# Multi-branch transformer forward pass with attention, Fourier and convolution mixing, and experts

A Trainium2 kernel in raw Bass, and a series of changes to it. Each change is traced through the code, then its result is given.

The kernel records every instruction as an `Op` on one of five engine queues; each `Op` names earlier ops that it waits on, and `finish` turns these into semaphore counts, one semaphore per lane. Weights stream by DMA through a ring of twelve SBUF slots, and `Cut` splits each slot that it loads into a high and a low F32R part, so that `mm3` forms a product from three matmuls in PSUM. Many activations and temporaries live in one `arena`, which `arena_r` overlays as F32R, and phases reuse it after `q.fence()`, which makes each compute engine's next op wait for the last op of every compute engine. Attention units, modulation strips and other generators are interleaved step by step by `weave`. The same-engine wait on the previous op is the `chain` argument; with `chain=False` only the listed waits and those of a pending fence hold.

## The inputs

The reference program's inputs, by name, type and shape:

~~~text
x: float32 [1, 256, 1024]
c: float32 [1, 1024]
positions: int32 [1, 256]
ada_w: float32 [2, 2, 1024, 3072]
ada_b: float32 [2, 2, 3072]
mix_norm_g: float32 [2, 1024]
ffn_norm_g: float32 [2, 1024]
fc_w_in: float32 [1, 1024, 1536]
conv_w: float32 [1, 31, 512]
conv_b: float32 [1, 512]
conv_ln_g: float32 [1, 512]
conv_ln_b: float32 [1, 512]
fc_w_out: float32 [1, 1024, 1024]
attn_w_qkv: float32 [1, 1024, 1536]
attn_sink: float32 [1, 16]
attn_w_out: float32 [1, 1024, 1024]
router_w: float32 [2, 1024, 16]
router_b: float32 [2, 16]
moe_w_gate: float32 [2, 16, 1024, 1024]
moe_w_up: float32 [2, 16, 1024, 1024]
moe_w_down: float32 [2, 16, 1024, 1024]
final_norm_g: float32 [1024]
ffn1_norm_2: float32 [2, 1024]
ffn1_wi_2: float32 [2, 1024, 5632]
ffn1_wo_2: float32 [2, 2816, 1024]
mix_norm_2: float32 [2, 1024]
w_in_2: float32 [2, 1024, 6328]
mla_q_norm_2: float32 [2, 256]
mla_w_uq_2: float32 [2, 256, 768]
mla_kv_norm_2: float32 [2, 128]
mla_w_ukv_2: float32 [2, 128, 1024]
mla_qk_gain_q_2: float32 [2, 96]
mla_qk_gain_k_2: float32 [2, 96]
nsa_q_gain_2: float32 [2, 64]
nsa_k_gain_2: float32 [2, 64]
cmp_pos_k_2: float32 [2, 32, 64]
cmp_pos_v_2: float32 [2, 32, 64]
cmp_wk1_2: float32 [2, 2048, 128]
cmp_wk2_2: float32 [2, 128, 64]
cmp_wv1_2: float32 [2, 2048, 128]
cmp_wv2_2: float32 [2, 128, 64]
proj_sb_2: float32 [2, 512, 1024]
proj_mla_2: float32 [2, 512, 1024]
proj_nsa_2: float32 [2, 512, 1024]
w_out_2: float32 [2, 1024, 1024]
ffn2_norm_2: float32 [2, 1024]
ffn2_wi_2: float32 [2, 1024, 5632]
ffn2_wo_2: float32 [2, 2816, 1024]
~~~

## The kernel

This version passes the check below. Parts that the changes do not touch are left out, as marked.

~~~python
import math
import numpy as np
import concourse.bass as bass
from concourse import mybir
from concourse.alu_op_type import AluOpType as ALU
F32 = mybir.dt.float32
I32 = mybir.dt.int32
F32R = mybir.dt.float32r
ACT = mybir.ActivationFunctionType
AX = mybir.AxisListType
P = 128
S = 256
TT = S // P
D = 1024
KT = D // P
EPS = 1e-6
NEG = -1e30
N_EXP, CAP = 16, 32
GRP = P // CAP
N_GRP = N_EXP // GRP
D_FF = 2816
FT = D_FF // P
CONV_K, CONV_CH = 31, 512
PAD = CONV_K // 2
HD = 64
CMP_N = (S - 32) // 16 + 1
C_SBQ, C_SBK, C_SBV, C_CQ, C_CKV, C_KR = 0, 512, 1024, 1536, 1792, 1920
C_NQ, C_CK, C_CV, C_SK, C_SV, C_WK, C_WV, C_GATE, C_MERGE = 1952, 2464, 2592, 2720, 2848, 2976, 3104, 3232, 3256
SLOT = 2048
N_SLOT = 12
STEPS_A = (1, 1, 3)
STEPS_B = (1, 1, 2)
STEPS_C = 1
class Loop:
    def __init__(self, trips, parent):
        self.trips, self.parent = trips, parent
        self.items, self.base, self.per, self.i = [], {}, {}, None
class Op:
    def __init__(self, engine, emit, waits, loop, lane=None):
        self.engine, self.emit, self.waits, self.loop = engine, emit, waits, loop
        self.lane = lane or engine
        self.step = 16 if lane else 1
        self.signals = bool(lane)
        self.at = 0
class Prev:
    def __init__(self, op):
        self.op = op
class Queues:
    def __init__(self, nc):
        self.nc = nc
        self.engines = {"pe": nc.tensor, "act": nc.scalar, "dve": nc.vector, "pool": nc.gpsimd, "sp": nc.sync}
        self.top = Loop(1, None)
        self.cur = self.top
        self.last = {}
        self.pending = {}
        self.sems = {}
    def add(self, engine, emit, after=(), chain=False, lane=None):
        waits = [w for w in after if w is not None]
        if chain and self.last.get(engine):
            waits.append(self.last[engine])
        waits += self.pending.pop(engine, [])
        op = Op(engine, emit, waits, self.cur, lane)
# ... lines 63 to 66 left out
    def pe(self, emit, after=()):
        return self.add("pe", emit, after)
    def act(self, emit, after=(), chain=True):
        return self.add("act", emit, after, chain)
    def dve(self, emit, after=(), chain=True):
        return self.add("dve", emit, after, chain)
    def pool(self, emit, after=(), chain=True):
        return self.add("pool", emit, after, chain)
    def dma(self, lane, out, in_, after=(), engine="sp"):
        e = self.engines[engine]
        return self.add(engine, lambda: e.dma_start(out(), in_()), after, lane=lane)
    def fence(self):
        for e in ("pe", "act", "dve", "pool"):
            self.pending[e] = [op for n, op in self.last.items() if n != "sp"]
    def loop(self, trips):
        return _Body(self, trips)
    def finish(self):
        def mark(node):
            for it in node.items:
                if type(it) is Loop:
                    mark(it)
                else:
                    for w in it.waits:
                        (w.op if type(w) is Prev else w).signals = True
        def count(node):
            n = {}
            for it in node.items:
                if type(it) is Loop:
                    it.base = dict(n)
                    count(it)
                    for lane, c in it.per.items():
                        n[lane] = n.get(lane, 0) + c * it.trips
                elif it.signals:
                    n[it.lane] = n.get(it.lane, 0) + it.step
                    it.at = n[it.lane]
            node.per = n
        mark(self.top)
        count(self.top)
        for lane in self.top.per:
            self.sems[lane] = self.nc.alloc_semaphore("s_" + lane)
        for name in self.engines:
            self.put_out(name, self.top, {}, ())
# ... lines 109 to 153 left out
    def has(self, name, node):
        return any(self.has(name, it) if type(it) is Loop else it.engine == name for it in node.items)
class _Body:
    def __init__(self, q, trips):
        self.q, self.trips = q, trips
# ... lines 159 to 164 left out
    def __exit__(self, *_):
        self.q.cur = self.node.parent
class Slot:
    def __init__(self, ap, lane):
        self.ap, self.lane = ap, lane
        self.freed = []
        self.held = False
        self.first = None
class Ring:
    def __init__(self, q, tensor):
        self.q = q
        self.slots = [Slot(tensor[:, n, :], f"w{n}") for n in range(N_SLOT)]
        self.n, self.limit = 0, N_SLOT
    def load(self, *pieces):
        while self.slots[self.n].held:
            self.n = (self.n + 1) % self.limit
        slot = self.slots[self.n]
        slot.held = True
        self.n = (self.n + 1) % self.limit
        after, tok = list(slot.freed), None
        for view, src in pieces:
            tok = self.q.dma(slot.lane, lambda view=view: view(slot.ap), src, after)
            if after is not None and self.q.cur is not self.q.top and slot.first is None:
                slot.first = tok
            after = []
        return slot, tok
    def free(self, slot, op):
        if op.engine == "pe":
            op.lane = "freed"
        slot.freed = [op]
        slot.held = False
    def enter(self):
        self.start = self.n
        for s in self.slots:
            s.first = None
    def leave(self):
        assert self.n == self.start
        for s in self.slots:
            s.first.waits.append(Prev(s.freed[0]))
            s.first = None
    def lend(self, n):
        self.limit = N_SLOT - n
        self.n %= self.limit
    def take_back(self):
        for s in self.slots[self.limit:]:
            s.freed = [self.q.last[e] for e in ("pe", "act", "dve")]
        self.limit = N_SLOT
def _rope(pos, n, theta=10000.0):
    inv = np.exp(np.float32(-math.log(theta)) * np.arange(n, dtype=np.float32) * np.float32(2.0 / (2 * n))).astype(np.float32)
    ang = pos.astype(np.float32)[:, None] * inv[None, :]
    return np.cos(ang).astype(np.float32), np.sin(ang).astype(np.float32)
def _tiles(a):
    t = a.shape[0] // P
    return a.reshape(t, P, -1).transpose(1, 0, 2).reshape(P, -1)
# ... lines 219 to 259 left out
COLS = [("c", 8), ("mix_norm_g", 16), ("ffn_norm_g", 16), ("ada_b", 96), ("conv_w", 124), ("conv_b", 4),
        ("conv_ln_g", 4), ("conv_ln_b", 4), ("ffn1_norm_2", 16), ("mix_norm_2", 16), ("ffn2_norm_2", 16),
        ("mla_q_norm_2", 4), ("mla_kv_norm_2", 2), ("cmp_pos_k_2", 64), ("cmp_pos_v_2", 64)]
ROWS = [("attn_sink", 16), ("router_b", 32), ("mla_qk_gain_q_2", 192), ("mla_qk_gain_k_2", 192),
        ("nsa_q_gain_2", 128), ("nsa_k_gain_2", 128)]
def _offsets(parts):
    out, at = {}, 0
    for name, n in parts:
        out[name] = (at, n)
        at += n
    return out, at
# ... lines 271 to 284 left out
def pack_rows(x):
    return np.ascontiguousarray(np.concatenate([np.asarray(x[n]).reshape(1, k) for n, k in ROWS], 1))
def build(nc, A, consts, n_col, n_row, dbg=None):
    q = Queues(nc)
    pe, act, dve, pool = q.pe, q.act, q.dve, q.pool
    T, V, C, G = nc.tensor, nc.vector, nc.scalar, nc.gpsimd
    def sb(name, *shape, dt=F32):
        return nc.alloc_sbuf_tensor(name, [P, *shape], dt)
# ... lines 293 to 316 left out
    ARENA = 15076
    arena_at = -(-nc.sbuf_base // 32) * 32
    arena = sb("arena", ARENA)
    psum = nc.alloc_psum_tensor("psum", [P, 8, 512], F32)
    def K(name):
        a, n = off[name]
        return const_sb[:, a:a + n]
    def col(name, a=0, n=None):
        o, full = col_off[name]
        return col_sb[:, o + a:o + a + (n or full - a)]
    def row(name, a=0, n=None):
        o, full = row_off[name]
        return row_sb[:, o + a:o + a + (n or full - a)]
    LENT = 6
    arena_r = nc.alloc_sbuf_tensor_at("arena_r", [P, ARENA], F32R, offset=arena_at)
    hT_r = nc.alloc_sbuf_tensor_at("hT_r", [P, TT, D], F32R, offset=hT_at)
    lent_r = nc.alloc_sbuf_tensor_at("lent_r", [P, LENT * SLOT], F32R, offset=ring_at + (N_SLOT - LENT) * SLOT * 4)
    def shaped(v, shape):
        names = "abcd"[:len(shape)]
        if len(shape) == 1:
            return v
        return v.rearrange(f"p ({' '.join(names)}) -> p {' '.join(names)}", **dict(zip(names, shape[:-1])))
    top, lent = [0], [0]
    def take(*shape, rounded=False):
        a, n = top[0], int(np.prod(shape))
        top[0] += n
        assert top[0] <= ARENA, ("arena", top[0])
        return shaped((arena_r if rounded else arena)[:, a:a + n], shape)
    def borrow(*shape, rounded=False):
        a, n = lent[0], int(np.prod(shape))
        lent[0] += n
# ... lines 348 to 353 left out
    def mm(out, lhsT, rhs, start, stop, after=(), **kw):
        return pe(lambda: T.matmul(out, lhsT, rhs, start=start, stop=stop, **kw), after)
    def tp(out, in_, after=()):
        k = in_.shape[0]
        return pe(lambda: T.transpose(out, in_, ident[0:k, 0:k]), after)
    def tt(out, a, b, op, after=(), **kw):
        return dve(lambda: V.tensor_tensor(out, a, b, op), after, **kw)
    def ts(out, a, s1, s2=None, op0=ALU.mult, op1=None, after=(), **kw):
        if op1 is None:
            return dve(lambda: V.tensor_scalar(out, a, s1, None, op0), after, **kw)
        return dve(lambda: V.tensor_scalar(out, a, s1, s2, op0, op1), after, **kw)
    def stt(out, a, s, b, op0, op1, after=(), **kw):
        return dve(lambda: V.scalar_tensor_tensor(out, a, s, b, op0, op1), after, **kw)
    def cp(out, a, after=(), **kw):
        return dve(lambda: V.tensor_copy(out, a), after, **kw)
    def red(out, a, op, after=(), **kw):
        return dve(lambda: V.tensor_reduce(out, a, AX.X, op), after, **kw)
    def af(out, a, f, after=(), chain=True, **kw):
        return act(lambda: C.activation(out, a, f, **kw), after, chain)
    def wide(ap, n):
        return ap.unsqueeze(1).broadcast_to([ap.shape[0], n, ap.shape[1]])
    def deep(ap, n):
        return ap.unsqueeze(2).broadcast_to([ap.shape[0], ap.shape[1], n])
    q.dma("in", lambda: const_sb[:, :], lambda: A["consts"])
# ... lines 378 to 384 left out
    def rsqrt_mean(out, sums, n):
        ts(out, sums, 1.0 / n, EPS, ALU.mult, ALU.add)
        af(out, out, ACT.Sqrt, [q.last["dve"]])
        return dve(lambda: V.reciprocal(out, out), [q.last["act"]])
    def normalise():
# ... lines 390 to 396 left out
        return [af(xn[:, 0, :], x[:, 0, :], ACT.Copy, [r], scale=stat[:, 4:5]),
                ts(xn[:, 1, :], x[:, 1, :], stat[:, 5:6])]
    def to_hT(done, scale, shift=None, parts=None, whole=True):
        src, dst = xn, hT
        freed = {}
        for k in range(KT):
            b = k % 4
            for t in range(TT):
                m = tp(psum[:, b, t * P:(t + 1) * P], src[:, t, k * P:(k + 1) * P], [done[t], freed.get(b)])
            s1 = scale[:, k:k + 1]
            if parts:
                if shift is not None:
                    a = af(dst[:, k, :], psum[:, b, 0:S], ACT.Identity, [m], chain=False, scale=s1, bias=shift[:, k:k + 1])
                    freed[b] = a
                    split(parts[0][:, k, :], parts[1][:, k, :], dst[:, k, :], [a])
                    continue
                a = af(parts[0][:, k, :], psum[:, b, 0:S], ACT.Copy, [m], chain=False, scale=s1)
                if whole:
                    ts(dst[:, k, :], psum[:, b, 0:S], s1, after=[a], chain=False)
                freed[b] = stt(parts[1][:, k, :], psum[:, b, 0:S], s1, parts[0][:, k, :].bitcast(F32), ALU.mult,
                               ALU.subtract, [a], chain=False)
            elif k % 2:
                kw = {"bias": shift[:, k:k + 1]} if shift is not None else {}
                f = ACT.Identity
                freed[b] = af(dst[:, k, :], psum[:, b, 0:S], f, [m, *done], chain=False, scale=s1, **kw)
            elif shift is not None:
                freed[b] = ts(dst[:, k, :], psum[:, b, 0:S], s1, shift[:, k:k + 1], ALU.mult, ALU.add, [m], chain=False)
            else:
                freed[b] = ts(dst[:, k, :], psum[:, b, 0:S], s1, after=[m], chain=False)
        return [q.last["dve"], q.last["act"]]
    def split(high, low, src, after=()):
        a = af(high, src, ACT.Copy, after, chain=False)
        return tt(low, src, high.bitcast(F32), ALU.subtract, [a], chain=False)
    def mm3(out, lhsT, rhs, start, stop, after=()):
        mm(out, lhsT[0], rhs[0], start, False, after)
        mm(out, lhsT[0], rhs[1], False, False)
        return mm(out, lhsT[1], rhs[0], False, stop)
    class Cut:
        def __init__(self, room):
            self.bufs = [(room(SLOT, rounded=True), room(SLOT, rounded=True)) for _ in range(2)]
            self.read = [None, None]
            self.ready = [None, None]
            self.n = 0
        def load(self, *pieces):
            b = self.n % 2
            self.n += 1
            slot, tok = ring.load(*pieces)
            done = split(*self.bufs[b], slot.ap, [tok, self.read[b]])
            ring.free(slot, done)
            self.ready[b] = [done, done]
            return b
# ... lines 448 to 453 left out
        def other_half(self):
            slot, tok = self.begun
            high, low = self.bufs[0]
            half = slice(SLOT // 2, SLOT)
            done = split(high[:, half], low[:, half], slot.ap[:, half], [tok])
            ring.free(slot, done)
            self.ready[0].append(done)
            return 0
        def part(self, b, at, n):
            return tuple(v[:, at:at + n] for v in self.bufs[b])
        def wait(self, b, at, n):
            return self.ready[b][(at + n - 1) // (SLOT // 2)]
    def in_turn(cut, pieces, begun=False):
        nxt = cut.other_half() if begun else cut.load(*pieces[0])
        for n in range(len(pieces)):
            cur, nxt = nxt, cut.load(*pieces[n + 1]) if n + 1 < len(pieces) else None
            yield cur
    def rows_piece_product(cut, buf, high, low, k0, kt, banks, after=()):
        ks = (k0, k0 + 1)
        order = [(k, b) for k in ks for b in range(4)] if k0 + 2 < kt else [(k, b) for b in range(4) for k in ks]
        ms = {}
        for k, b in order:
            tok_t = slice(b // 2 * P, (b // 2 + 1) * P)
            at = (k - k0) * D + (b % 2) * 512
            ms[b] = mm3(psum[:, banks[b], :], (high[:, k, tok_t], low[:, k, tok_t]), cut.part(buf, at, 512),
                        k == 0, k == kt - 1, [cut.wait(buf, at, 512), *after])
        cut.read[buf] = ms[3]
        return ms
    def rows_product(cut, pieces, high, low, banks, after=()):
        for n, buf in enumerate(in_turn(cut, pieces)):
            ms = rows_piece_product(cut, buf, high, low, 2 * n, 2 * len(pieces), banks, after)
        return ms
    def modulation(layer, which, part, banks, keep=None):
        w = A["ada_w"][layer, which]
        evac = {}
        for n in range(6):
            b = banks[n % 2]
            for half in range(2):
                slot, tok = ring.load((lambda s: s.rearrange("p (k n) -> p k n", k=4),
                                       lambda w=w, n=n, half=half: w[half * 512:(half + 1) * 512, n * 512:(n + 1) * 512]
                                       .rearrange("(k p) n -> p k n", p=P)))
                for k in range(4):
                    m = mm(psum[32 * k:32 * k + 32, b, :], cond[:, half * 4 + k, :],
                           slot.ap[:, k * 512:(k + 1) * 512], half == 0, half == 1,
                           [tok, cond_ready, evac.get(b)], tile_position=(0, 32 * k))
                ring.free(slot, m)
                yield
            evac[b] = af(part[:, n, :], psum[:, b, :], ACT.Copy, [m], chain=False)
        done = q.last["act"]
        flat = part.rearrange("p a b -> p (a b)")
        bias = A["ada_b"][layer, which:which + 1]
        slot, tok = ring.load((lambda s: s[0:1, 0:2 * D], lambda: bias[:, 0:2 * D]),
                              (lambda s: s[32:33, 0:D], lambda: bias[:, 2 * D:3 * D]))
        one = K("pick")
        n_col, at_bias = 16, slot
        if keep is not None:
            n_col = 24
            more, more_tok = ring.load((lambda s: s[0:1, 0:D], lambda: bias[:, 2 * D:3 * D]))
        for k in range(n_col):
            if k == 16:
                at_bias, tok = more, more_tok
            mm(psum[:, banks[0], k:k + 1], flat[:, k * P:(k + 1) * P], one[:, 0:1], True, False, [done])
            m = mm(psum[:, banks[0], k:k + 1], at_bias.ap[0:1, (k % 16) * P:(k % 16 + 1) * P], one[0:1, 0:1],
                   False, True, [tok])
            if k % 8 == 7:
                yield
        if keep is not None:
            af(keep[:, :], psum[:, banks[0], 0:24], ACT.Copy, [m], chain=False)
            ring.free(slot, m)
            ring.free(more, m)
            return
        af(mods[which][:, :], psum[:, banks[0], 0:16], ACT.Copy, [m], chain=False)
        yield
        for n in range(2):
            half = slice(n * 512, (n + 1) * 512)
            mm(psum[:, banks[1], :], one, part[:, 4 + n, :], True, False, [q.last["act"]])
            m = mm(psum[:, banks[1], :], one[32:33, :], slot.ap[32:33, half], False, True)
            af(gates_b[which][:, half], psum[:, banks[1], :], ACT.Copy, [m], chain=False)
        ring.free(slot, m)
    def spread(gate, columns, tmp, banks):
        c = cp(tmp, deep(columns, P))
        for k in range(KT):
            m = mm(psum[:, banks[k // 4], (k % 4) * P:(k % 4 + 1) * P], tmp[:, k, :], ident, True, True, [c])
        for n in range(2):
            af(gate[:, n * 512:(n + 1) * 512], psum[:, banks[n], :], ACT.Copy, [m], chain=False)
    def modulated(layer, which, norm_name, parts=None, first=None, mod_cols=None):
# ... lines 540 to 545 left out
        return to_hT(done, gain_col, mod_cols, parts)
    def add_gated(banks, ms, which):
        for t in range(TT):
            for n in range(2):
                half = slice(n * 512, (n + 1) * 512)
                r = tt(xn[:, t, half], psum[:, banks[t * 2 + n], :], gates_b[which][:, half], ALU.mult,
                       [ms[t * 2 + n]], chain=False)
            tt(x[:, t, :], x[:, t, :], xn[:, t, :], ALU.add)
        return r
    def rows_piece(w, k0, nk, width=D):
        return (lambda s: s[:, 0:nk * width].rearrange("p (k n) -> p k n", k=nk),
                lambda: w[k0 * P:(k0 + nk) * P, :].rearrange("(k p) n -> p k n", p=P))
    def cols_chunk(w, c0, n, nk=KT, at=0):
        return (lambda s: s[:, at:at + nk * n].rearrange("p (k n) -> p k n", k=nk),
                lambda: w[:, c0:c0 + n].rearrange("(k p) n -> p k n", p=P))
    def experts(layer, background):
        xg = take(N_GRP + 1, KT, P)
        y = take(D)
        xn_high = shaped(arena_r[:, top[0]:top[0] + TT * D], (TT, D))
        xn_low = hT_r[:, :, :]
        stage = take(KT, P)
        hid = take(D)
        hidT = take(KT, P)
        gated = hid
        slotT, work, work2, affT = (y[:, n * S:(n + 1) * S] for n in range(4))
        aff = take(TT, N_EXP)
        at = top[0]
        sel = take(TT, N_EXP, CAP)
        sel_r = shaped(arena_r[:, at:top[0]], (TT, N_EXP, CAP))
        ret = take(N_GRP + 1, S)
        ret_now = take(S)
        slot_tok = take(TT, N_EXP)
        slot, tok = ring.load((lambda s: s[:, 0:KT * N_EXP].rearrange("p (k n) -> p k n", k=KT),
                               lambda: A["router_w"][layer].rearrange("(k p) n -> p k n", p=P)))
        for t in range(TT):
            for k in range(KT):
                m = mm(psum[:, 0, t * 16:t * 16 + 16], hT[:, k, t * P:(t + 1) * P],
                       slot.ap[:, k * 16:(k + 1) * 16], k == 0, k == KT - 1, [tok])
        ring.free(slot, m)
        tt(aff, psum[:, 0, 0:32].rearrange("p (t e) -> p t e", t=TT), wide(row("router_b", layer * 16, 16), TT),
           ALU.add, [m])
        red(stat[:, 8:10], aff, ALU.max)
        tt(aff, aff, deep(stat[:, 8:10], N_EXP), ALU.subtract)
        af(aff, aff, ACT.Exp, [q.last["dve"]])
        for t in range(TT):
            next(background, None)
# ... lines 592 to 622 left out
        for k in range(KT):
# ... lines 624 to 628 left out
            out = xg[:, 0:N_GRP, k, :]
            src = psum[:, b, :].rearrange("p (g c) -> p g c", g=N_GRP)
            if k % 2:
                freed[b] = af(out, src, ACT.Identity, [m, sel_ready], chain=False, scale=gain_col[:, k:k + 1],
                              bias=mods[1][:, k:k + 1])
            else:
                freed[b] = ts(out, src, gain_col[:, k:k + 1], mods[1][:, k:k + 1], ALU.mult, ALU.add, [m], chain=False)
        gathered = [q.last["act"], q.last["dve"]]
        pool(lambda: G.memset(xg[:, N_GRP], 0.0))
        pool(lambda: G.memset(ret[:, N_GRP], 0.0))
        gathered_m = m
        for t in range(TT):
            tt(sel[:, t], sel_r[:, t].bitcast(F32), deep(aff[:, t, :], CAP), ALU.mult, [gathered_m])
        sel_gated = q.last["dve"]
        for g in range(N_GRP):
            for t in range(TT):
                m = tp(psum[:, 4 + g // 2, (g % 2) * S + t * P:(g % 2) * S + (t + 1) * P],
                       flat[:, t, g * P:(g + 1) * P], [sel_gated])
        for h in range(2):
            cp(ret[:, 2 * h:2 * h + 2, :], psum[:, 4 + h, :].rearrange("p (g s) -> p g s", g=2), [m])
        cp(ret_now, ret[:, 0, :])
        run(background)
        cp(stage, xg[:, 0], gathered)
        q.fence()
# ... lines 653 to 655 left out
        with q.loop(N_GRP) as L:
            staged = None
            def matrix(w, lhs, banks, after):
                for kp in range(KT // 2):
                    got = [ring.load((lambda s: s.rearrange("p (k n) -> p k n", k=2),
# ... lines 661 to 703 left out
        q.fence()
    def run(steps):
        for _ in steps:
            pass
    def weave(background, steps, *streams):
        streams = list(streams)
        while streams:
            for st in list(streams):
                for _ in range(st[1]):
                    if next(st[0], streams) is streams:
                        streams.remove(st)
                        break
                for _ in range(steps):
                    next(background, None)
    def attention(units, room, score_banks=((0, 1), (2, 3)), turn_banks=(4, 5), out_bank=6):
        bufs = [(room(4, S), room(2, 4, P), room(32)) for _ in range(2)]
        state, turned = {}, {}
        def front(u, n):
            E, _, st = bufs[n % 2]
            nk = u["keys"]
            w = nk * P
            old, before = state.get(n - 2), state.get(n - len(score_banks))
            for j, h in enumerate(u["heads"]):
                b = score_banks[n % len(score_banks)][j % 2]
                m = mm(psum[:, b, (j // 2) * S:(j // 2) * S + w], u["q"](h)[:, u["t"] * P:(u["t"] + 1) * P],
                       u["k"](h)[:, 0:w], True, True, [before["read"] if before else None])
            b = score_banks[n % len(score_banks)][0]
            ps = psum[:, b:b + 2, :].rearrange("p b (j k) -> p (b j) k", j=2)[:, :, 0:w]
            Ew = E[:, :, 0:w]
            r = stt(Ew, ps, u["scale"], wide(u["mask"], 4), ALU.mult, ALU.add, [m, old["tr"] if old else None])
            mx = red(st[:, 0:4], Ew, ALU.max)
            if u.get("sink") is not None:
                sink = even_odd(u["sink"])
                tt(halves(st[:, 0:4]), halves(st[:, 0:4]), sink, ALU.max)
                tt(halves(st[:, 12:16]), sink, halves(st[:, 0:4]), ALU.subtract)
            ng = ts(st[:, 4:8], st[:, 0:4], -1.0)
            if u.get("sink") is not None:
                af(st[:, 12:16], st[:, 12:16], ACT.Exp, [ng])
            for j in range(4):
                e = af(E[:, j, 0:w], E[:, j, 0:w], ACT.Exp, [ng], chain=False, bias=st[:, 4 + j:5 + j],
                       accum_out=st[:, 8 + j:9 + j])
            state[n] = {"read": r, "exp": e}
        def back(u, n):
            E, PT, st = bufs[n % 2]
            nk = u["keys"]
            w = nk * P
            me = state[n]
            old = state.get(n - 2)
            e = me["exp"]
            if u.get("sink") is not None:
                tt(st[:, 8:12], st[:, 8:12], st[:, 12:16], ALU.add, [e])
            dve(lambda: V.reciprocal(st[:, 16:20], st[:, 8:12]), [e])
            if u.get("gate") is not None:
                tt(halves(st[:, 16:20]), halves(st[:, 16:20]), even_odd(u["gate"]), ALU.mult)
            nm = tt(E[:, :, 0:w], E[:, :, 0:w], deep(st[:, 16:20], w), ALU.mult)
            prev = state.get(n - 1)
            me["evac"] = []
            for kt in range(nk):
                b = turn_banks[kt % len(turn_banks)]
                for j in range(4):
                    me["tr"] = tp(psum[:, b, j * P:(j + 1) * P], E[:, (j % 2) * 2 + j // 2, kt * P:(kt + 1) * P],
                                  [nm, turned.get(b)])
                turned[b] = af(PT[:, kt, :, :], psum[:, b, :].rearrange("p (j c) -> p j c", j=4), ACT.Copy,
                               [me["tr"], old["pv"] if old else None], chain=False)
                me["evac"].append(turned[b])
            ob = out_bank
            for j, h in enumerate(u["heads"]):
                for kt in range(nk):
                    o = 64 * (j % 2)
                    m = mm(psum[o:o + 64, ob, (j // 2) * P:(j // 2 + 1) * P], u["v"](h, kt), PT[:, kt, j, :],
                           kt == 0, kt == nk - 1, [*me["evac"], prev["done"] if prev else None])
            me["pv"] = m
            src = psum[:, ob, 0:2 * P].rearrange("p (a c) -> p a c", a=2)
            dst = u["out"]
            if u.get("add"):
                me["done"] = tt(dst, dst, src, ALU.add, [m])
            else:
                me["done"] = cp(dst, src, [m])
        for n, u in enumerate(units):
            front(u, n)
            yield
            if n:
                back(units[n - 1], n - 1)
                yield
        back(units[-1], len(units) - 1)
    def even_odd(v):
        return v.rearrange("p (a b) -> p b a", b=2)
    def halves(v):
        return v.rearrange("p (b a) -> p b a", b=2)
    def head_norm(v, heads, width, gain, sums, tmp):
        v4 = v.rearrange("p t (h d) -> p t h d", d=width)
# ... lines 795 to 815 left out
    def fourier_conv(cut, parts):
# ... lines 817 to 824 left out
        conv = take(4, S)
        conv2 = take(4, S)
        sig = take(4, S)
        mid = take(4, 2, 2 * P)
        msq = take(S)
        rstd = take(S)
        pool(lambda: G.memset(glu, 0.0))
        freed = {}
        weights = in_turn(cut, pieces, begun=True)
        for n, f in enumerate(tiles):
            if n % 2 == 0:
                buf = next(weights)
            b = n % 8
            for k in range(KT):
                at = k * 2 * P + (n % 2) * P
                m = mm3(psum[:, b, 0:S], cut.part(buf, at, P), (high[:, k, :], low[:, k, :]),
                        k == 0, k == KT - 1, [cut.wait(buf, at, P), *in_ready, freed.get(b)])
            cut.read[buf] = m
            if f < 4:
                freed[b] = af(uf[:, f, :], psum[:, b, 0:S], ACT.Copy, [m], chain=False)
            elif f < 8:
                freed[b] = cp(conv[:, f - 4, :], psum[:, b, 0:S], [m], chain=False)
            else:
                freed[b] = a = af(sig[:, f - 8, :], psum[:, b, 0:S], ACT.Sigmoid, [m], chain=False)
                tt(glu[:, f - 8, PAD:PAD + S], conv[:, f - 8, :], sig[:, f - 8, :], ALU.mult, [a, q.last["pool"]])
        uf_done = q.last["act"]
        tap = {}
        for k in range(CONV_K):
            dst, acc = ((conv, conv2), (conv2, conv))[k % 2]
            for ch in range(4):
                wk = col("conv_w", ch * CONV_K + k, 1)
                src = glu[:, ch, k:k + S]
                if k == 0:
                    tap[ch] = ts(dst[:, ch, :], src, wk, col("conv_b", ch, 1), ALU.mult, ALU.add, chain=ch == 0)
                else:
                    tap[ch] = stt(dst[:, ch, :], src, wk, acc[:, ch, :], ALU.mult, ALU.add, [tap[ch]], chain=False)
        for g in range(4):
            for t in range(TT):
                m = mm(psum[:, g, t * S:(t + 1) * S], uf[:, g, t * P:(t + 1) * P], K("dft_ch"), True, True, [uf_done, freed[g]])
            af(mid[:, g], psum[:, g, :].rearrange("p (t c) -> p t c", t=2), ACT.Copy, [m], chain=False)
        mid_done = q.last["act"]
        for g in range(4):
            n = 0
            for part, mat in ((0, "dft_cos"), (1, "dft_sin")):
                for t in range(TT):
                    m = mm(psum[:, 4 + g, 0:S], mid[:, g, t, part * P:(part + 1) * P], K(mat)[:, t * S:(t + 1) * S],
                           n == 0, n == 3, [mid_done, freed[4 + g]])
                    n += 1
            split(high[:, g, :], low[:, g, :], psum[:, 4 + g, 0:S], [m])
        run(modulation(0, 1, take(6, 512), [0, 1]))
        for ch in range(4):
            m = mm(psum[:, 0, 0:S], K("mean"), conv[:, ch, :], ch == 0, ch == 3, [q.last["dve"], q.last["act"]])
        tt(conv2, conv, wide(psum[:, 0, 0:S], 4), ALU.subtract, [m])
        tt(conv, conv2, conv2, ALU.mult)
        for ch in range(4):
            m = mm(psum[:, 1, 0:S], K("mean"), conv[:, ch, :], ch == 0, ch == 3, [q.last["dve"]])
# ... lines 881 to 883 left out
        tt(conv2, conv2, wide(rstd, 4), ALU.mult)
        done = q.last["dve"]
        for ch in range(4):
            a = af(conv[:, ch, :], conv2[:, ch, :], ACT.Silu, [done], scale=col("conv_ln_g", ch, 1),
# ... lines 888 to 894 left out
    def windowed(cut, parts):
        top[0] = 0
        high, low = parts
        w = A["attn_w_qkv"][0]
        pieces = [[(lambda s: s.rearrange("p (k n) -> p k n", k=4),
                    lambda n=n, h=h: w[h * 512:(h + 1) * 512, n * 512:(n + 1) * 512]
                    .rearrange("(k p) n -> p k n", p=P))] for n in range(3) for h in range(2)]
        in_ready = modulated(1, 0, "mix_norm_g", parts, lambda: cut.load_half(*pieces[0]), mods_ahead)
        ang, r, cos, sin = take(TT, 32), take(TT, 32), take(TT, 32), take(TT, 32)
        kdup = take(TT, 4, 2, HD)
        v = take(TT, 4 * HD)
        qT, kT, oT = take(8, S), take(4, S), take(8, S)
        mark = top[0]
        raw = take(TT, 1536)
        qr = take(TT, D)
        t1, t2 = take(16, 32), take(16, 32)
        cp(r[:, :, 0], pos_i[:, :])
        for t in range(TT):
            ts(ang[:, t, :], K("inv"), r[:, t, 0:1])
        big = 1.5 * 2.0 ** 23
        ts(r, ang, 1.0 / (2 * math.pi), big, ALU.mult, ALU.add)
# ... lines 916 to 918 left out
        c3 = 2 * math.pi - c1 - c2
        for part in (c1, c2, c3):
            stt(ang, r, -part, ang, ALU.mult, ALU.add)
        ts(ang, ang, math.pi, -math.pi, ALU.min, ALU.max)
# ... lines 923 to 927 left out
        for n in range(3):
            b = [2 * n, 2 * n + 1]
            for h in range(2):
                buf = next(weights)
                for k in range(4):
                    for t in range(TT):
                        kk, tok_t = 4 * h + k, slice(t * P, (t + 1) * P)
                        m = mm3(psum[:, b[t], :], (high[:, kk, tok_t], low[:, kk, tok_t]), cut.part(buf, k * 512, 512),
                                kk == 0, kk == KT - 1, [cut.wait(buf, k * 512, 512), *in_ready])
                cut.read[buf] = m
            for t in range(TT):
                cp(raw[:, t, n * 512:(n + 1) * 512], psum[:, b[t], :], [m, q.last["act"]], chain=False)
        for t in range(TT):
            v4 = raw[:, t, 0:D].rearrange("p (h d) -> p h d", d=HD)
            o4 = qr[:, t, :].rearrange("p (h d) -> p h d", d=HD)
            rope(o4[:, :, 0:32], o4[:, :, 32:64], v4[:, :, 0:32], v4[:, :, 32:64], wide(cos[:, t, :], 16),
                 wide(sin[:, t, :], 16), t1, t2)
            k4 = raw[:, t, D:D + 256].rearrange("p (h d) -> p h d", d=HD)
            rope(kdup[:, t, :, 0, 0:32], kdup[:, t, :, 0, 32:64], k4[:, :, 0:32], k4[:, :, 32:64],
                 wide(cos[:, t, :], 4), wide(sin[:, t, :], 4), t1[:, 0:4], t2[:, 0:4])
            cp(kdup[:, t, :, 1, :], kdup[:, t, :, 0, :])
            cp(v[:, t, :], raw[:, t, 1280:1536])
        ready = q.last["dve"]
        spread(gates_b[0], mods_ahead[:, 16:24], raw[:, 0, 0:D].rearrange("p (k n) -> p k n", k=KT), [6, 7])
        for k in range(12):
            b = k % 4
            for t in range(TT):
                src = qr[:, t, k * P:(k + 1) * P] if k < 8 else kdup[:, t, k - 8].rearrange("p a d -> p (a d)")
                m = tp(psum[:, b, t * P:(t + 1) * P], src, [ready, fr[b] if k >= 4 else None])
            if k == 0:
                fr = {}
            dst = qT[:, k, :] if k < 8 else kT[:, k - 8, :]
            fr[b] = (af(dst, psum[:, b, 0:S], ACT.Copy, [m], chain=False) if k % 2 else
                     cp(dst, psum[:, b, 0:S], [m], chain=False))
        q.fence()
        top[0] = mark
        units = []
        for hg in range(4):
            for t in range(TT):
                units.append(dict(
                    heads=range(4 * hg, 4 * hg + 4), t=t, keys=2, mask=K("mask_lo" if t == 0 else "mask_hi"),
                    scale=HD ** -0.5, sink=row("attn_sink", 4 * hg, 4),
                    q=lambda h: qT[64 * (h % 2):64 * (h % 2) + 64, h // 2, :],
                    k=lambda h: kT[64 * (h % 2):64 * (h % 2) + 64, h // 4, :],
                    v=lambda h, kt: v[:, kt, (h // 4) * HD:(h // 4 + 1) * HD],
                    out=oT[:, 2 * hg:2 * hg + 2, t * P:(t + 1) * P]))
        mod = modulation(1, 1, take(6, 512), [7, 7])
        weave(mod, 1, (attention(units, take), 1))
        run(mod)
        q.fence()
        split(high, low, oT)
        m = rows_product(cut, [[rows_piece(A["attn_w_out"][0], k0, 2)] for k0 in range(0, KT, 2)], high, low,
                         [0, 1, 2, 3], [q.last["dve"]])
        ring.take_back()
        add_gated([0, 1, 2, 3], m, 0)
        q.fence()
    def swiglu(layer, norm, wi, wo):
# ... lines 985 to 989 left out
        hT_low = take(KT, S, rounded=True)
        hid_high, hid_low = take(FT, S, rounded=True), take(FT, S, rounded=True)
        q.fence()
        def up(f):
            half = KT * P
            return cols_chunk(wi, f * P, P), cols_chunk(wi, D_FF + f * P, P, at=half)
        done = normalise()
        cut.load_half(*up(0))
        in_ready = to_hT(done, col(norm, layer * 8, 8), parts=(hT_high, hT_low), whole=False)
        nxt = cut.other_half()
        moving = lambda k: (hT_high[:, k, :], hT_low[:, k, :])
        bank_free, hid_read = {}, {}
        for f in range(FT):
            buf = nxt
            nxt = cut.load(*(up(f + 1) if f + 1 < FT else [rows_piece(wo, 0, 2)]))
            b = 4 + f % 4
            for part in range(2):
                for k in range(KT):
                    at = (part * KT + k) * P
                    m = mm3(psum[:, b, part * S:(part + 1) * S], cut.part(buf, at, P), moving(k),
                            k == 0, k == KT - 1, [cut.wait(buf, at, P), *in_ready, bank_free.get(b)])
            cut.read[buf] = m
            a = af(silu, psum[:, b, 0:S], ACT.Silu, [m, q.last["dve"]])
            bank_free[b] = h = tt(hid[:, f % 2, :], psum[:, b, S:2 * S], silu, ALU.mult, [a, hid_read.get(f % 2)])
            hid_read[f % 2] = last = split(hid_high[:, f, :], hid_low[:, f, :], hid[:, f % 2, :], [h])
        for k0 in range(0, FT, 2):
            buf = nxt
            if k0 + 2 < FT:
                nxt = cut.load(rows_piece(wo, k0 + 2, 2))
            ms = rows_piece_product(cut, buf, hid_high, hid_low, k0, FT, [0, 1, 2, 3], [last])
        for b in range(4):
            xs = x[:, b // 2, (b % 2) * 512:(b % 2 + 1) * 512]
            stt(xs, psum[:, b, :], 0.5, xs, ALU.mult, ALU.add, [ms[b]], chain=False)
        q.fence()
    def mixer(layer):
        top[0], lent[0] = 0, 0
        w = A["w_in_2"][layer]
        cut = Cut(take)
        hT_high, hT_low = take(KT, S, rounded=True), take(KT, S, rounded=True)
        top[0] = 0
        oT = take(3, 4, S)
        mark_o = top[0]
# ... lines 1032 to 1058 left out
        for c0, dst, sc in feature:
            buf = next(weights)
            for f in range(2):
                b = 4 + n % 4
                for k in range(KT):
                    at = (k * 2 + f) * P
                    m = mm3(psum[:, b, 0:S], cut.part(buf, at, P), (hT_high[:, k, :], hT_low[:, k, :]),
                            k == 0, k == KT - 1, [cut.wait(buf, at, P), *in_ready, bank_free.get(b)])
                bank_free[b] = (af(dst(f), psum[:, b, 0:S], ACT.Copy, [m], chain=False, scale=sc) if n % 2 else
                                ts(dst(f), psum[:, b, 0:S], sc, after=[m], chain=False))
                n += 1
            cut.read[buf] = m
        for c0, width, dst in token:
            banks = (0, 1) if c0 == C_SBV else (2, 3)
            for h in range(2):
                buf = next(weights)
                for k in range(4):
                    for t in range(TT):
                        tok_t = slice(t * P, (t + 1) * P)
                        m = mm3(psum[:, banks[t], 0:width], (hT_high[:, 4 * h + k, tok_t], hT_low[:, 4 * h + k, tok_t]),
                                cut.part(buf, k * width, width), h + k == 0, h * 4 + k == KT - 1,
                                [cut.wait(buf, k * width, width), *in_ready])
                cut.read[buf] = m
            cp(dst(0), psum[:, banks[0], 0:width], [m], chain=False)
# ... lines 1083 to 1217 left out
        def compress():
# ... lines 1219 to 1223 left out
            TB = take(32, 2, 16)
# ... lines 1225 to 1313 left out
        def nq_ready():
            return fill_done[0]
# ... lines 1316 to 1320 left out
            def heads22(m):
                return m.unsqueeze(1).unsqueeze(1).broadcast_to([P, 2, 2, 32])
# ... lines 1323 to 1474 left out
WEIGHTS = ["x", "positions", "ada_w", "ada_b", "fc_w_in", "fc_w_out", "attn_w_qkv", "attn_w_out", "router_w",
# ... lines 1476 to 1487 left out
def declare(nc, arrays):
    A = {}
    for n, a in arrays.items():
        A[n] = nc.dram_tensor("in_" + n, a.shape, mybir.dt.from_np(a.dtype), kind="ExternalInput").ap()
    A["out"] = nc.dram_tensor("out_dram", (1, S, D), F32, kind="ExternalOutput").ap()
    return A
def kernel(**inputs):
# ... lines 1495 to 1498 left out
    A = declare(nc, arrays)
# ... lines 1500 to 1503 left out
~~~

## The check

Each version is built for the chip and then run in the instruction-level simulator with its race detector on. The run must end, and the outputs must be finite and agree with the reference within bounds. A version can fail by a data race (a PSUM bank conflict among them), a semaphore race, a deadlock, NaN or inf, wrong values, a read of memory that it has not written, or a refusal by the build. The simulator fills memory that was never written with NaN and refuses most reads of bytes that still belong to an earlier tile.

## Change 1, to the kernel above

~~~diff
--- before.py
+++ after.py
@@ -998,7 +998,7 @@
         in_ready = to_hT(done, col(norm, layer * 8, 8), parts=(hT_high, hT_low), whole=False)
         nxt = cut.other_half()
         moving = lambda k: (hT_high[:, k, :], hT_low[:, k, :])
-        bank_free, hid_read = {}, {}
+        bank_free, hid_read, hid_cut = {}, {}, []
         for f in range(FT):
             buf = nxt
             nxt = cut.load(*(up(f + 1) if f + 1 < FT else [rows_piece(wo, 0, 2)]))
@@ -1011,12 +1011,13 @@
             cut.read[buf] = m
             a = af(silu, psum[:, b, 0:S], ACT.Silu, [m, q.last["dve"]])
             bank_free[b] = h = tt(hid[:, f % 2, :], psum[:, b, S:2 * S], silu, ALU.mult, [a, hid_read.get(f % 2)])
-            hid_read[f % 2] = last = split(hid_high[:, f, :], hid_low[:, f, :], hid[:, f % 2, :], [h])
+            hid_read[f % 2] = split(hid_high[:, f, :], hid_low[:, f, :], hid[:, f % 2, :], [h])
+            hid_cut.append(hid_read[f % 2])
         for k0 in range(0, FT, 2):
             buf = nxt
             if k0 + 2 < FT:
                 nxt = cut.load(rows_piece(wo, k0 + 2, 2))
-            ms = rows_piece_product(cut, buf, hid_high, hid_low, k0, FT, [0, 1, 2, 3], [last])
+            ms = rows_piece_product(cut, buf, hid_high, hid_low, k0, FT, [0, 1, 2, 3], [hid_cut[k0 + 1]])
         for b in range(4):
             xs = x[:, b // 2, (b % 2) * 512:(b % 2 + 1) * 512]
             stt(xs, psum[:, b, :], 0.5, xs, ALU.mult, ALU.add, [ms[b]], chain=False)
~~~

Each `wo` piece in `swiglu` now waits on the split of its own second hidden tile, `hid_cut[k0 + 1]`, instead of on the last split. Two things are to be checked: whether that one wait covers both engines' writes of `hid_high` and `hid_low` for tiles `k0` and `k0 + 1`, and whether PSUM banks 0 to 3 have been evacuated by `to_hT` before the first product writes them.

In `split` the ACT copy writes `high`, and the DVE subtraction that writes `low` waits on it through `[a]`; the returned op is that subtraction. Piece `k0` reads tiles `k0` and `k0 + 1` and waits on `hid_cut[k0 + 1]`. The subtraction of tile `k0` stands earlier on the DVE queue, which the Trainium skill, page "PSUM — Partial Sum Buffer", gives as strict FIFO, and it too waited for its own ACT copy. All four writes precede the product. The list has `FT` = 22 entries and the largest index is 21.

`to_hT` fills bank `k % 4`. With `parts` given, no shift and `whole=False`, each fill of a bank is read by one ACT copy and one DVE `stt`. `in_ready` holds the last op of both engines, those of `k = 7`, so it covers every earlier evacuation.

Every up product carries `*in_ready`, writes only banks `4 + f % 4`, and precedes the first `wo` product on the in-order PE queue. Banks 0 to 3 are therefore empty of readers when `k == 0` starts them.

Verdict: it passes the check.

Result: the version passed the check.

## Change 2, on top of change 1

This one passes the check and is taken as given; later changes start from it.

~~~diff
--- before.py
+++ after.py
@@ -29,7 +29,8 @@
 SLOT = 2048
 N_SLOT = 12
 STEPS_A = (1, 1, 3)
-STEPS_B = (1, 1, 2)
+STEPS_B = (1, 1, 1)
+N_EARLY = 6
 STEPS_C = 1
 class Loop:
     def __init__(self, trips, parent):
@@ -757,6 +758,8 @@
                 tt(halves(st[:, 16:20]), halves(st[:, 16:20]), even_odd(u["gate"]), ALU.mult)
             nm = tt(E[:, :, 0:w], E[:, :, 0:w], deep(st[:, 16:20], w), ALU.mult)
             prev = state.get(n - 1)
+            if prev:
+                finish(units[n - 1], prev)
             me["evac"] = []
             for kt in range(nk):
                 b = turn_banks[kt % len(turn_banks)]
@@ -766,6 +769,7 @@
                 turned[b] = af(PT[:, kt, :, :], psum[:, b, :].rearrange("p (j c) -> p j c", j=4), ACT.Copy,
                                [me["tr"], old["pv"] if old else None], chain=False)
                 me["evac"].append(turned[b])
+            yield
             ob = out_bank
             for j, h in enumerate(u["heads"]):
                 for kt in range(nk):
@@ -773,19 +777,21 @@
                     m = mm(psum[o:o + 64, ob, (j // 2) * P:(j // 2 + 1) * P], u["v"](h, kt), PT[:, kt, j, :],
                            kt == 0, kt == nk - 1, [*me["evac"], prev["done"] if prev else None])
             me["pv"] = m
-            src = psum[:, ob, 0:2 * P].rearrange("p (a c) -> p a c", a=2)
+        def finish(u, me):
+            src = psum[:, out_bank, 0:2 * P].rearrange("p (a c) -> p a c", a=2)
             dst = u["out"]
             if u.get("add"):
-                me["done"] = tt(dst, dst, src, ALU.add, [m])
+                me["done"] = tt(dst, dst, src, ALU.add, [me["pv"]])
             else:
-                me["done"] = cp(dst, src, [m])
+                me["done"] = cp(dst, src, [me["pv"]])
         for n, u in enumerate(units):
             front(u, n)
             yield
             if n:
-                back(units[n - 1], n - 1)
+                yield from back(units[n - 1], n - 1)
                 yield
-        back(units[-1], len(units) - 1)
+        yield from back(units[-1], len(units) - 1)
+        finish(units[-1], state[len(units) - 1])
     def even_odd(v):
         return v.rearrange("p (a b) -> p b a", b=2)
     def halves(v):
@@ -828,19 +834,21 @@
         mid = take(4, 2, 2 * P)
         msq = take(S)
         rstd = take(S)
+        mod = modulation(0, 1, take(6, 512), [6, 7])
         pool(lambda: G.memset(glu, 0.0))
         freed = {}
         weights = in_turn(cut, pieces, begun=True)
         for n, f in enumerate(tiles):
             if n % 2 == 0:
                 buf = next(weights)
-            b = n % 8
+            b = n % 6
             for k in range(KT):
                 at = k * 2 * P + (n % 2) * P
                 m = mm3(psum[:, b, 0:S], cut.part(buf, at, P), (high[:, k, :], low[:, k, :]),
                         k == 0, k == KT - 1, [cut.wait(buf, at, P), *in_ready, freed.get(b)])
             cut.read[buf] = m
             if f < 4:
+                next(mod)
                 freed[b] = af(uf[:, f, :], psum[:, b, 0:S], ACT.Copy, [m], chain=False)
             elif f < 8:
                 freed[b] = cp(conv[:, f - 4, :], psum[:, b, 0:S], [m], chain=False)
@@ -862,16 +870,19 @@
             for t in range(TT):
                 m = mm(psum[:, g, t * S:(t + 1) * S], uf[:, g, t * P:(t + 1) * P], K("dft_ch"), True, True, [uf_done, freed[g]])
             af(mid[:, g], psum[:, g, :].rearrange("p (t c) -> p t c", t=2), ACT.Copy, [m], chain=False)
+            next(mod)
         mid_done = q.last["act"]
         for g in range(4):
             n = 0
             for part, mat in ((0, "dft_cos"), (1, "dft_sin")):
                 for t in range(TT):
-                    m = mm(psum[:, 4 + g, 0:S], mid[:, g, t, part * P:(part + 1) * P], K(mat)[:, t * S:(t + 1) * S],
-                           n == 0, n == 3, [mid_done, freed[4 + g]])
+                    b = (4, 5, 0, 1)[g]
+                    m = mm(psum[:, b, 0:S], mid[:, g, t, part * P:(part + 1) * P], K(mat)[:, t * S:(t + 1) * S],
+                           n == 0, n == 3, [mid_done, freed[b]])
                     n += 1
-            split(high[:, g, :], low[:, g, :], psum[:, 4 + g, 0:S], [m])
-        run(modulation(0, 1, take(6, 512), [0, 1]))
+            split(high[:, g, :], low[:, g, :], psum[:, b, 0:S], [m])
+            next(mod)
+        run(mod)
         for ch in range(4):
             m = mm(psum[:, 0, 0:S], K("mean"), conv[:, ch, :], ch == 0, ch == 3, [q.last["dve"], q.last["act"]])
         tt(conv2, conv, wide(psum[:, 0, 0:S], 4), ALU.subtract, [m])
@@ -905,8 +916,9 @@
         v = take(TT, 4 * HD)
         qT, kT, oT = take(8, S), take(4, S), take(8, S)
         mark = top[0]
+        strips = take(6, 512)
         raw = take(TT, 1536)
-        qr = take(TT, D)
+        qr = xn
         t1, t2 = take(16, 32), take(16, 32)
         cp(r[:, :, 0], pos_i[:, :])
         for t in range(TT):
@@ -937,6 +949,9 @@
                 cut.read[buf] = m
             for t in range(TT):
                 cp(raw[:, t, n * 512:(n + 1) * 512], psum[:, b[t], :], [m, q.last["act"]], chain=False)
+        mod = modulation(1, 1, strips, [7, 7])
+        for _ in range(N_EARLY):
+            next(mod)
         for t in range(TT):
             v4 = raw[:, t, 0:D].rearrange("p (h d) -> p h d", d=HD)
             o4 = qr[:, t, :].rearrange("p (h d) -> p h d", d=HD)
@@ -948,7 +963,7 @@
             cp(kdup[:, t, :, 1, :], kdup[:, t, :, 0, :])
             cp(v[:, t, :], raw[:, t, 1280:1536])
         ready = q.last["dve"]
-        spread(gates_b[0], mods_ahead[:, 16:24], raw[:, 0, 0:D].rearrange("p (k n) -> p k n", k=KT), [6, 7])
+        spread(gates_b[0], mods_ahead[:, 16:24], raw[:, 0, 0:D].rearrange("p (k n) -> p k n", k=KT), [4, 5])
         for k in range(12):
             b = k % 4
             for t in range(TT):
@@ -960,7 +975,7 @@
             fr[b] = (af(dst, psum[:, b, 0:S], ACT.Copy, [m], chain=False) if k % 2 else
                      cp(dst, psum[:, b, 0:S], [m], chain=False))
         q.fence()
-        top[0] = mark
+        top[0] = mark + 6 * 512
         units = []
         for hg in range(4):
             for t in range(TT):
@@ -971,7 +986,6 @@
                     k=lambda h: kT[64 * (h % 2):64 * (h % 2) + 64, h // 4, :],
                     v=lambda h, kt: v[:, kt, (h // 4) * HD:(h // 4 + 1) * HD],
                     out=oT[:, 2 * hg:2 * hg + 2, t * P:(t + 1) * P]))
-        mod = modulation(1, 1, take(6, 512), [7, 7])
         weave(mod, 1, (attention(units, take), 1))
         run(mod)
         q.fence()
~~~

## Change 3, on top of change 2

~~~diff
--- before.py
+++ after.py
@@ -841,14 +841,13 @@
         for n, f in enumerate(tiles):
             if n % 2 == 0:
                 buf = next(weights)
-            b = n % 6
+            b = n % 8
             for k in range(KT):
                 at = k * 2 * P + (n % 2) * P
                 m = mm3(psum[:, b, 0:S], cut.part(buf, at, P), (high[:, k, :], low[:, k, :]),
                         k == 0, k == KT - 1, [cut.wait(buf, at, P), *in_ready, freed.get(b)])
             cut.read[buf] = m
             if f < 4:
-                next(mod)
                 freed[b] = af(uf[:, f, :], psum[:, b, 0:S], ACT.Copy, [m], chain=False)
             elif f < 8:
                 freed[b] = cp(conv[:, f - 4, :], psum[:, b, 0:S], [m], chain=False)
~~~

The tile loop of `fourier_conv` goes back to eight PSUM banks, and `mod` is first advanced after that loop. Two things are to be checked: whether the first `modulation` matmuls into banks 6 and 7 are ordered after the evacuation of the tiles left there, and whether `freed[b]` for banks 4, 5, 0 and 1 with `mid_done` covers their last readers.

The indices `f < 4`, `f - 4` and `f - 8` give twelve tiles, so with `n % 8` only tiles 6 and 7 use banks 6 and 7. `modulation` lists `[tok, cond_ready, evac.get(b)]`, without `freed`. At `n = 8`, `next(weights)` makes `in_turn` load the piece for tiles 10 and 11. That load's `split` is queued on ACT and DVE behind the evacuations of tiles 6 and 7, and its subtraction waits on its ACT copy. Both queues are strict FIFO, and tile 10's matmuls wait on the subtraction through `cut.wait`. The first `next(mod)` comes after tile 11 and after the `g = 0` transform on PE, so both banks are drained whichever engine evacuated them.

Banks 4 and 5 were last filled by tiles 4 and 5, whose evacuations are `freed[4]` and `freed[5]`. Banks 0 and 1 were refilled by the channel transform and read by the ACT copies into `mid[:, 0]` and `mid[:, 1]`. `mid_done` is the last ACT op after that loop, the copy into `mid[:, 3]`, so it covers both. The matmuls list `[mid_done, freed[b]]`.

Verdict: it passes the check.

Result: the version passed the check.

## Change 4, on top of change 2

~~~diff
--- before.py
+++ after.py
@@ -963,7 +963,7 @@
             cp(kdup[:, t, :, 1, :], kdup[:, t, :, 0, :])
             cp(v[:, t, :], raw[:, t, 1280:1536])
         ready = q.last["dve"]
-        spread(gates_b[0], mods_ahead[:, 16:24], raw[:, 0, 0:D].rearrange("p (k n) -> p k n", k=KT), [4, 5])
+        spread(gates_b[0], mods_ahead[:, 16:24], raw[:, 0, 0:D].rearrange("p (k n) -> p k n", k=KT), [6, 7])
         for k in range(12):
             b = k % 4
             for t in range(TT):
@@ -975,7 +975,7 @@
             fr[b] = (af(dst, psum[:, b, 0:S], ACT.Copy, [m], chain=False) if k % 2 else
                      cp(dst, psum[:, b, 0:S], [m], chain=False))
         q.fence()
-        top[0] = mark + 6 * 512
+        top[0] = mark
         units = []
         for hg in range(4):
             for t in range(TT):
~~~

In `windowed`, `spread` uses banks 6 and 7 again, and the arena pointer returns to `mark` before attention's buffers are taken. Two things are to be checked: whether the strip that `mod` has in bank 7 after `N_EARLY` steps is evacuated before `spread` writes that bank, and whether attention's buffers leave the bytes of `strips` intact until `modulation` has read them.

Each strip takes two steps of `modulation`, and its `af` is emitted at the start of the step after. Six steps therefore leave strip 2 in bank 7. `spread` with `[6, 7]` fills all 512 columns of bank 7 for `k` = 4 to 7, waiting only on `c`, so strip 2 is lost. Both writers are PE in program order, so this fault would show in the compared outputs, after the run.

Attention's first buffer starts at `mark`: `E` has 1024 words, then `PT` has 1024, so `PT[:, 1]` is words 1536 to 2047 from `mark`. `strips[:, 3]` is the same 512 words.

`weave` alternates one attention step with one `mod` step. Steps seven and eight issue strip 3's matmuls beside `front(0)` and `front(1)`. Next, `back` of unit 0 issues transposes into bank 5 and an ACT copy of them into `PT[:, 1]`; step nine then issues strip 3's evacuation. Both are `chain=False`. The evacuation waits only on strip 3's last matmul, which precedes those transposes. No wait orders the two ACT writes, and unit 0's products may read strip values: a data race.

Verdict: it fails with a data race.

Result: the version failed with a data race.

~~~text
RaceCondition: Single-core race (core 0)
WRITE(arena) without proper synchronization with prior op WRITE(arena) which is Activation instruction #158, but this WRITE is only synchronized with Activation instructions through #151.
Prior Instruction I-10859 : ACT Activation wait:S[s_pe]>=114 out=[dt.float32@arena_set+8448:[[15076, 128], [1, 512]]] in=[dt.float32@psum_set+2560:[[4096, 128], [1, 512]], 0, 1, 0] func=ActivationFunctionType.Copy  update:S[s_act]++1
Current Instruction I-10861 : ACT Activation wait:S[s_freed]>=237 out=[dt.float32@arena_set+8448:[[15076, 128], [1, 512]]] in=[dt.float32@psum_set+3584:[[4096, 128], [1, 512]], 0, 1, 0] func=ActivationFunctionType.Copy  update:S[s_act]++1
~~~
